# A change to a kernel

A Trainium2 kernel in Tile. Each change is traced through the code before it is run; then its result is given, and at the end why.

## The inputs

From the reference program:

~~~python
D_MODEL = 1024
BATCH = 1
SEQ = 1024
DEPTH = 1
HG_HEADS = 8
HG_KEY_DIM = 128
HG_VAL_DIM = D_MODEL // HG_HEADS
HG_KEY = HG_HEADS * HG_KEY_DIM
HG_VAL = HG_HEADS * HG_VAL_DIM
HG_CHUNK = 64
SG_GROUPS = 8
SG_GROUP_DIM = 64
SG_WIDTH = SG_GROUPS * SG_GROUP_DIM
SG_CHUNK = 128
FFN_HIDDEN = ((8 * D_MODEL // 3 + 255) // 256) * 256
PLE_DIM = 256
EPS = 1e-6
IN_SPLITS = (HG_KEY, HG_KEY, HG_KEY, HG_VAL, HG_VAL, SG_WIDTH, SG_WIDTH, D_MODEL, D_MODEL)
N_IN = HG_KEY * 3 + HG_VAL * 2 + SG_WIDTH * 2 + D_MODEL * 2
kernel_name = "hgrn2_gmlp_gated_hybrid_encoder"
_drawn_inputs = setup_inputs
def setup_inputs(seed: int = 0) -> dict:
    key = jax.random.key(seed)
    ks = jax.random.split(key, 24)
    f32 = jnp.float32
    def nrm(k, shape, scale):
        return jax.random.normal(k, shape, f32) * scale
    def gain(k, shape):
        return 1.0 + 0.05 * jax.random.normal(k, shape, f32)
    return {
        "x": nrm(ks[0], (BATCH, SEQ, D_MODEL), 1.0),
        "p": nrm(ks[1], (DEPTH, BATCH, SEQ, PLE_DIM), 1.0),
        "norm_mix_pre": gain(ks[2], (DEPTH, D_MODEL)),
        "w_in": nrm(ks[3], (DEPTH, D_MODEL, N_IN), D_MODEL ** -0.5),
        "lb_gamma_fwd": nrm(ks[4], (DEPTH, HG_KEY), 0.1),
        "lb_gamma_bwd": nrm(ks[5], (DEPTH, HG_KEY), 0.1),
        "hg_norm": gain(ks[6], (DEPTH, HG_VAL)),
        "sg_w": nrm(ks[7], (DEPTH, SG_GROUPS, SG_CHUNK, SG_CHUNK), SG_CHUNK ** -0.5),
        "sg_b": gain(ks[8], (DEPTH, SG_GROUPS, SG_CHUNK)),
        "sg_ln_g": gain(ks[9], (DEPTH, SG_WIDTH)),
        "sg_ln_b": nrm(ks[10], (DEPTH, SG_WIDTH), 0.02),
        "w_a": nrm(ks[11], (DEPTH, HG_VAL, D_MODEL), HG_VAL ** -0.5),
        "w_b": nrm(ks[12], (DEPTH, SG_WIDTH, D_MODEL), SG_WIDTH ** -0.5),
        "w_out": nrm(ks[13], (DEPTH, D_MODEL, D_MODEL), D_MODEL ** -0.5),
        "norm_mix_post": gain(ks[14], (DEPTH, D_MODEL)),
        "norm_ffn_pre": gain(ks[15], (DEPTH, D_MODEL)),
        "w_gate": nrm(ks[16], (DEPTH, D_MODEL, FFN_HIDDEN), D_MODEL ** -0.5),
        "w_up": nrm(ks[17], (DEPTH, D_MODEL, FFN_HIDDEN), D_MODEL ** -0.5),
        "w_down": nrm(ks[18], (DEPTH, FFN_HIDDEN, D_MODEL), FFN_HIDDEN ** -0.5),
        "norm_ffn_post": gain(ks[19], (DEPTH, D_MODEL)),
        "w_ple": nrm(ks[20], (DEPTH, PLE_DIM, D_MODEL), PLE_DIM ** -0.5),
        "w_ple_gate": nrm(ks[21], (DEPTH, D_MODEL, D_MODEL), D_MODEL ** -0.5),
    }
def setup_inputs(seed=0):
    import zlib
    import numpy as np
    out = dict(_drawn_inputs(seed))
    spreads = {}
    factors = {'sg_ln_b': 5.571}
    for name, (base, spread) in spreads.items():
        noise = np.random.default_rng([zlib.crc32(name.encode()), seed]).standard_normal(out[name].shape)
        drawn = base * np.exp(spread * noise) if base else spread * noise
        out[name] = __import__('jax').numpy.asarray(drawn.astype(out[name].dtype))
    for name, factor in factors.items():
        out[name] = (out[name] * factor).astype(out[name].dtype)
    return out
~~~

## The kernel

This version passes the check below.

~~~python
from contextlib import ExitStack
import numpy as np
import concourse.bass as bass
import concourse.tile as tile
from concourse import mybir
from concourse._compat import with_exitstack
F32 = mybir.dt.float32
F32R = mybir.dt.float32r
U8 = mybir.dt.uint8
AF = mybir.ActivationFunctionType
ALU = mybir.AluOpType
PSUM = bass.MemoryType.PSUM
DRAM = bass.MemoryType.DRAM
P = 128
T = 1024
D = 1024
NT = T // P
KD = D // P
H = 8
NH = 512
SGW = 512
SGG = 8
SGE = 64
FFN = 2816
NF = FFN // P
EPS = 1e-6
TINY = float(np.finfo(np.float32).tiny)
LEVELS = [1, 2, 4, 8, 16, 32, 64]
@with_exitstack
def kernel_body(ctx: ExitStack, tc: tile.TileContext, a: dict, out: bass.AP):
    nc = tc.nc
    base = ctx.enter_context(tc.tile_pool(name="base", bufs=1))
    small = ctx.enter_context(tc.tile_pool(name="small", bufs=3))
    big = ctx.enter_context(tc.tile_pool(name="big", bufs=8))
    rawp = ctx.enter_context(tc.tile_pool(name="raw", bufs=2))
    whlp = ctx.enter_context(tc.tile_pool(name="whl", bufs=2))
    dram = ctx.enter_context(tc.tile_pool(name="dram", bufs=1, space=DRAM))
    psum = ctx.enter_context(tc.tile_pool(name="psum", bufs=1, space=PSUM))
    PS_BUFS = {"mm": 3, "sc": 2, "tr": 1, "st": 1, "o": 1}
    wide = ["mm", "sc", "mm", "st", "mm", "sc"]
    wide_at = [0]
    def ps_tile(tag):
        return psum.tile([P, NH], F32, name=f"ps_{tag}", tag=tag, bufs=PS_BUFS[tag])
    def ps_any():
        tag = wide[wide_at[0] % len(wide)]
        wide_at[0] += 1
        return ps_tile(tag)
    def phase(name, bufs=1):
        pool = tc.tile_pool(name=name, bufs=bufs, reuse_waits="tile")
        return pool, pool.__enter__()
    def close(*pools):
        for pool in pools:
            pool.__exit__(None, None, None)
    def t2(pool, role, bufs=2):
        return pool.tile([P, NH], F32, name=role, tag=role, bufs=bufs)
    def sm(role, w=1):
        return small.tile([P, w], F32, name=role, tag=role)
    v_d = dram.tile([H, P, NT, P], F32, name="v_d")
    m0_d = dram.tile([KD, P, T], F32, name="m0_d")
    sig_d = dram.tile([KD, P, T], F32, name="sig_d")
    at_d = dram.tile([H, P, T], F32, name="at_d")
    x2_d = dram.tile([NT, P, D], F32, name="x2_d")
    pw_d = dram.tile([NT, P, D], F32, name="pw_d")
    ident = base.tile([P, P], F32, name="ident")
    vec = base.tile([P, 6, 8], F32, name="vec")
    gmix, gffn = vec[:, 4], vec[:, 3]
    expo = base.tile([P, 8], F32, name="expo")
    nc.gpsimd.memset(expo, -0.5)
    def rstd_from(role, ssq, w, scale):
        v = sm(role + "v", w)
        nc.vector.tensor_scalar(out=v, in0=ssq, scalar1=scale, scalar2=EPS, op0=ALU.mult, op1=ALU.add)
        r = sm(role + "r", w)
        nc.gpsimd.tensor_tensor(out=r, in0=v, in1=expo[:, 0:w], op=ALU.pow)
        return r
    def rms(role, pieces):
        s2 = sm(role + "2", 2)
        for n, (junk, src) in enumerate(pieces):
            nc.scalar.activation(junk, src, AF.Square, accum_out=s2[:, n:n + 1])
        ssq = sm(role + "1")
        nc.vector.tensor_tensor(out=ssq, in0=s2[:, 0:1], in1=s2[:, 1:2], op=ALU.add)
        return rstd_from(role, ssq, 1, 1.0 / D)
    def split_into(hi, lo, src, eng=None):
        nc.scalar.activation(hi, src, AF.Copy)
        (eng or nc.vector).tensor_tensor(out=lo, in0=src, in1=hi.bitcast(F32), op=ALU.subtract)
    def load_split(src, shape, eng=None, pool=None, rpool=None):
        raw = (rpool or rawp).tile([P] + shape, F32, name="raw", tag="raw")
        nc.sync.dma_start(raw, src)
        hl = (pool or whlp).tile([P, 2] + shape, F32R, name="whl", tag="whl")
        split_into(hl[:, 0], hl[:, 1], raw, eng)
        return hl
    PASSES = ((0, 0), (0, 1), (1, 0))
    def mm3(ps, lhs, rhs, nk):
        n = nk * len(PASSES)
        i = 0
        for k in range(nk):
            for lp, rp in PASSES:
                nc.tensor.matmul(ps, lhsT=lhs(lp, k), rhs=rhs(rp, k), start=(i == 0), stop=(i == n - 1))
                i += 1
    def new_fm(name):
        return [[big.tile([P, 4, NH], F32R, name=f"{name}{p}{g}", tag="big") for g in range(2)] for p in range(2)]
    def fm_rhs(fm):
        return lambda p, k: fm[p][k // 4][:, k % 4, :]
    def fm_lhs(fm, col):
        return lambda p, k: fm[p][k // 4][:, k % 4, col * P:(col + 1) * P]
    def to_fm(fm, col, src, gvec, tags=("tr", "tr")):
        for g in range(2):
            s = src(g)
            tp = ps_tile(tags[g])
            for i in range(4):
                nc.tensor.transpose(tp[:, i * P:(i + 1) * P], s[:, i * P:(i + 1) * P], ident)
            hi = fm[0][g][:, :, col * P:(col + 1) * P]
            lo = fm[1][g][:, :, col * P:(col + 1) * P]
            gs = [gvec[:, 4 * g + i:4 * g + i + 1] for i in range(4)]
            for i in range(4):
                nc.scalar.activation(hi[:, i], tp[:, i * P:(i + 1) * P], AF.Identity, scale=gs[i])
            for i in range(4):
                nc.vector.scalar_tensor_tensor(
                    out=lo[:, i], in0=tp[:, i * P:(i + 1) * P], scalar=gs[i], in1=hi[:, i].bitcast(F32),
                    op0=ALU.mult, op1=ALU.subtract)
    c_p01, p01 = phase("p01")
    c_sgu, sgu = phase("sgu")
    masks = p01.tile([P, len(LEVELS), P], U8, name="masks")
    c_x, p0x = phase("p0x", 3)
    c_r, p0r = phase("p0r", 2)
    c_w, p0w = phase("p0w", 6)
    c_t, p0t = phase("p0t", 2)
    vn = sgu.tile([P, NT, SGW], F32, name="vn")
    u = sgu.tile([P, NT, SGW], F32, name="u")
    lng = sgu.tile([P, SGW], F32, name="lng")
    lnb = sgu.tile([P, SGW], F32, name="lnb")
    wst = sgu.tile([P, SGG, P], F32, name="wst")
    sgb = sgu.tile([P, SGG], F32, name="sgb")
    xs = {}
    def load_x(t):
        xs[t] = p0x.tile([P, D], F32, name="xt", tag="xt")
        for e in range(2 if t == 0 else 1):
            es = slice(e * NH, (e + 1) * NH) if t == 0 else slice(0, D)
            nc.sync.dma_start(xs[t][:, es], a["x"][t, :, es])
    load_x(0)
    nc.sync.dma_start(vec, a["vec"])
    nc.sync.dma_start(ident, a["ident"])
    lbt = p01.tile([P, 2, 8], F32, name="lbt")
    oml = p01.tile([P, 2, 8], F32, name="oml")
    tml = p01.tile([P, 2, 8], F32, name="tml")
    gam = vec[:, 0:2]
    e0 = p01.tile([P, 2, 8], F32, name="e0")
    nc.vector.tensor_tensor(out=e0, in0=gam, in1=gam, op=ALU.subtract)
    nc.scalar.activation(e0, e0, AF.Exp)
    rs = p01.tile([P, 2, 8], F32, name="rs")
    nc.vector.reciprocal(out=rs, in_=e0)
    nc.vector.tensor_tensor(out=rs, in0=e0, in1=rs, op=ALU.mult)
    nc.vector.tensor_tensor(out=lbt, in0=rs, in1=rs, op=ALU.subtract)
    nc.vector.tensor_scalar(out=oml, in0=lbt, scalar1=-1.0, scalar2=1.0, op0=ALU.mult, op1=ALU.add)
    nc.vector.tensor_scalar(out=tml, in0=lbt, scalar1=-1.0, scalar2=TINY, op0=ALU.mult, op1=ALU.add)
    hT = [new_fm("hTa"), new_fm("hTb")]
    def norm_x(t):
        xt = xs[t]
        junk = [t2(p0t, "junk", 1) for _ in range(2)]
        r = rms("r", [(junk[e], xt[:, e * NH:(e + 1) * NH]) for e in range(2)])
        nc.vector.tensor_scalar(out=xt, in0=xt, scalar1=r, scalar2=None, op0=ALU.mult)
        to_fm(hT[t // 4], t % 4, lambda g: xt[:, g * NH:(g + 1) * NH], gmix, ("sc", "sc"))
    def ev_v(t, ps):
        g = u[:, t]
        nc.scalar.activation(g, ps, AF.Gelu)
    def layer_norm(t):
        g = u[:, t]
        st = sm("bn", 6)
        nc.vector.bn_stats(out=st, in_=g)
        mv = sm("mean", 2)
        nc.vector.bn_aggr(out=mv, in_=st)
        r = rstd_from("ln", mv[:, 1:2], 1, 1.0)
        c = t2(p0t, "c", 1)
        nc.vector.tensor_scalar(out=c, in0=g, scalar1=mv[:, 0:1], scalar2=r, op0=ALU.subtract, op1=ALU.mult)
        nc.gpsimd.tensor_tensor(out=c, in0=c, in1=lng, op=ALU.mult)
        nc.gpsimd.tensor_tensor(out=vn[:, t], in0=c, in1=lnb, op=ALU.add)
    def ev_i(half):
        def f(t, ps):
            s = t2(p0t, "vs", 2)
            nc.scalar.activation(s, ps, AF.Copy)
            nc.sync.dma_start(v_d[half * 4:half * 4 + 4, :, t, :].rearrange("h p v -> p h v"),
                              s.rearrange("p (h v) -> p h v", h=4))
        return f
    def ev_u(t, ps):
        nc.scalar.activation(u[:, t], ps, AF.Gelu)
    def load_tm(gi, kk):
        return load_split(a["w_tm"][gi, kk], [2, NH], nc.gpsimd if kk % 2 else nc.vector, p0w, p0r if kk % 2 else None)
    def tm_group(w, per_tile, ahead=None):
        for t in range(NT):
            ps = ps_tile(("mm", "st", "mm", "o", "mm")[t % 5]) if ahead is x_ahead else ps_any()
            mm3(ps, fm_lhs(hT[t // 4], t % 4), lambda p, k: w[k // 2][:, p, k % 2, :], KD)
            if ahead is not None:
                ahead(t)
            per_tile(t, ps)
    w = [load_tm(0, 0), load_tm(0, 1)]
    load_x(1)
    norm_x(0)
    w += [load_tm(0, 2), load_tm(0, 3)]
    load_x(2)
    norm_x(1)
    def x_ahead(t):
        if t + 3 < NT:
            load_x(t + 3)
        if t == 0:
            nc.sync.dma_start(lng, a["sg_ln_g"].partition_broadcast(P))
            nc.sync.dma_start(lnb, a["sg_ln_b"].partition_broadcast(P))
        if t + 2 < NT:
            norm_x(t + 2)
    tm_group(w, ev_v, x_ahead)
    w = [load_tm(1, kk) for kk in range(4)]
    nc.sync.dma_start(wst, a["wst"])
    nc.sync.dma_start(sgb, a["sgb"])
    mf = p0x.tile([P, len(LEVELS), P], F32, name="mf", tag="xt")
    nc.sync.dma_start(mf, a["masks"])
    nc.vector.tensor_copy(masks, mf)
    tm_group(w, ev_i(0), layer_norm)
    w = [load_tm(2, kk) for kk in range(4)]
    tm_group(w, ev_u)
    for g in range(SGG):
        ps = ps_any()
        es = slice(g * SGE, (g + 1) * SGE)
        pv = ps.rearrange("p (c e) -> p c e", e=SGE)
        nc.tensor.matmul(pv, lhsT=wst[:, g, :], rhs=vn[:, :, es], start=True, stop=True)
        nc.vector.scalar_tensor_tensor(out=u[:, :, es], in0=pv, scalar=sgb[:, g:g + 1], in1=u[:, :, es],
                                       op0=ALU.add, op1=ALU.mult)
    w = [load_tm(3, kk) for kk in range(4)]
    tm_group(w, ev_i(1))
    close(c_t, c_w, c_r, c_x)
    c_b, p1b = phase("p1b")
    c_t, p1t = phase("p1t", 2)
    bT = [p1b.tile([P, 4, T], F32R, name=f"bT{p}") for p in range(2)]
    for j in range(KD):
        wg = load_split(a["w_fm"][40 + j], [KD, P], nc.gpsimd)
        wb = load_split(a["w_b"][j], [4, P])
        m0 = p1t.tile([P, T], F32, name="m0", tag="m0")
        gates = []
        for n in range(2):
            ps = ps_any()
            mm3(ps, lambda p, k: wg[:, p, k, :], fm_rhs(hT[n]), KD)
            s = t2(p1t, "gb", 3)
            nc.scalar.activation(s, ps, AF.Sigmoid)
            gates.append(s)
        if j == 0:
            for t in range(NT):
                tp = ps_any()
                for i in range(4):
                    nc.tensor.transpose(tp[:, i * P:(i + 1) * P], u[:, t, i * P:(i + 1) * P], ident)
                split_into(bT[0][:, :, t * P:(t + 1) * P], bT[1][:, :, t * P:(t + 1) * P],
                           tp.rearrange("p (k t) -> p k t", k=4))
        for n in range(2):
            ps = ps_any()
            mm3(ps, lambda p, k: wb[:, p, k, :], lambda p, k: bT[p][:, k, n * NH:(n + 1) * NH], 4)
            nc.vector.tensor_tensor(out=m0[:, n * NH:(n + 1) * NH], in0=ps, in1=gates[n], op=ALU.mult)
        nc.sync.dma_start(m0_d[j], m0)
    close(c_t, c_b, c_sgu)
    c_hg, hg = phase("hg")
    c_t, t1 = phase("s1t", 2)
    class Head:
        pass
    def view(t, off, dims):
        tv = t[:]
        return bass.AP(tv.tensor, tv.offset + off, [list(tv.ap[0])] + dims)
    def proj(s, h, kinds):
        for kind in kinds:
            blk = {"q": 0, "f": 8, "b": 16, "g": 32}[kind] + h
            if kind == "q":
                s.q = hg.tile([P, T], F32, name="q", bufs=2)
            elif kind == "g":
                s.zg = hg.tile([P, T], F32, name="zg", bufs=2)
                s.v = hg.tile([P, NT, P], F32, name="v", bufs=2)
                nc.sync.dma_start(s.v, v_d[h])
            elif kind == "f":
                s.F = hg.tile([P, 2, T], F32, name="F")
                s.X = hg.tile([P, T], F32, name="X", bufs=3)
                s.Y = hg.tile([P, T], F32, name="Y", bufs=2)
            w = load_split(a["w_fm"][blk], [KD, P], nc.gpsimd)
            for n in range(2):
                ns = slice(n * NH, (n + 1) * NH)
                ps = ps_tile("mm")
                mm3(ps, lambda p, k: w[:, p, k, :], fm_rhs(hT[n]), KD)
                if kind in ("q", "g"):
                    dst = s.q if kind == "q" else s.zg
                    sg = t2(t1, "sq")
                    nc.scalar.activation(sg, ps, AF.Sigmoid)
                    nc.vector.tensor_tensor(out=dst[:, ns], in0=ps, in1=sg, op=ALU.mult)
                else:
                    d = 0 if kind == "f" else 1
                    om = oml[:, d, h:h + 1]
                    Fd = s.F[:, 1 - d, ns]
                    sg = t2(t1, "sk")
                    nc.scalar.activation(sg, ps, AF.Sigmoid, scale=-1.0)
                    nc.scalar.activation(Fd, ps, AF.Sigmoid)
                    sv = sg.rearrange("p (t h) -> p t h", h=2)
                    for par in range(2):
                        dst = (s.X if par == d else s.Y).rearrange("p (t h) -> p t h", h=2)
                        nc.scalar.activation(dst[:, n * NH // 2:(n + 1) * NH // 2, par], sv[:, :, par],
                                             AF.Identity, scale=om)
                    nc.vector.tensor_scalar(out=Fd, in0=Fd, scalar1=om, scalar2=tml[:, d, h:h + 1],
                                            op0=ALU.mult, op1=ALU.max)
                    nc.vector.tensor_scalar(out=Fd, in0=Fd, scalar1=lbt[:, d, h:h + 1], scalar2=None, op0=ALU.add)
    def scores(h, s):
        q, X, Y, F = s.q, s.X, s.Y, s.F
        QA = hg.tile([P, 2, T], F32, name="QA", bufs=2)
        ks = hg.tile([P, T], F32, name="ks")
        SC = hg.tile([P, NT, P], F32, name="SC", bufs=2)
        for d in range(2):
            nc.vector.tensor_tensor(out=QA[:, d], in0=q, in1=F[:, d], op=ALU.mult)
        nc.vector.tensor_tensor(out=ks, in0=X, in1=Y, op=ALU.add)
        for g in range(2):
            sp = ps_tile("sc")
            for i in range(4):
                cs = slice((4 * g + i) * P, (4 * g + i + 1) * P)
                nc.tensor.matmul(sp[:, i * P:(i + 1) * P], lhsT=ks[:, cs], rhs=q[:, cs], start=True, stop=True)
            nc.scalar.activation(SC[:, 4 * g:4 * g + 4], sp.rearrange("p (c t) -> p c t", c=4), AF.Copy)
        for li, m in enumerate(LEVELS):
            nb = T // m
            cb = P // (2 * m)
            def level(g):
                sp = ps_tile("sc")
                for i in range(4):
                    c = 4 * g + i
                    nc.tensor.matmul(
                        sp[:, i * P:(i + 1) * P], lhsT=X[:, c * P:(c + 1) * P],
                        rhs=view(QA, c * P, [[2 * m, cb], [T + m, 2], [1, m]]), start=True, stop=True)
                return sp
            def merge(g, sp):
                nc.vector.copy_predicated(
                    SC[:, 4 * g:4 * g + 4], masks[:, li, None, :].broadcast_to([P, 4, P]),
                    sp.rearrange("p (c t) -> p c t", c=4))
            sp0 = level(0)
            merge(0, sp0)
            sp1 = level(1)
            qd = [[T + m, 2], [2 * m, nb // 2], [1, m]]
            nc.vector.tensor_tensor(out=view(QA, 0, qd), in0=view(QA, 0, qd),
                                    in1=view(F, 1, [[nb - 1, 2], [2, nb // 2], [0, m]]), op=ALU.mult)
            X2 = hg.tile([P, T], F32, name="X", bufs=3)
            mid = [[4 * m, nb // 4], [1, 2 * m]]
            nc.scalar.activation(view(X2, m, mid), view(Y, m, mid), AF.Copy)
            for off, foff in ((0, nb + 1), (3 * m, 2)):
                dims = [[4 * m, nb // 4], [1, m]]
                nc.gpsimd.tensor_tensor(out=view(X2, off, dims), in0=view(X, off, dims),
                                        in1=view(F, foff, [[4, nb // 4], [0, m]]), op=ALU.mult)
            mid = [[4 * m, nb // 4], [m, 2], [1, m]]
            nc.gpsimd.tensor_tensor(out=view(Y, m, mid), in0=view(X, m, mid),
                                    in1=view(F, 0, [[4, nb // 4], [nb + 3, 2], [0, m]]), op=ALU.mult)
            X = X2
            merge(1, sp1)
            F2 = hg.tile([P, 2, nb // 2], F32, name=f"F{2 * m}", bufs=2 if m == 64 else 1)
            Fv = F.rearrange("p d (b h) -> p d b h", h=2)
            nc.vector.tensor_tensor(out=F2, in0=Fv[:, :, :, 0], in1=Fv[:, :, :, 1], op=ALU.mult)
            F = F2
        s.QA, s.SC, s.X, s.Y, s.F = QA, SC, X, Y, F
    def outputs(h, s):
        QA, SC, X, Y, F, v = s.QA, s.SC, s.X, s.Y, s.F, s.v
        S = hg.tile([P, 2, NT - 1, P], F32, name="S")
        orders = [list(range(NT - 1)), list(range(NT - 1, 0, -1))]
        prev = [None, None]
        for g0 in range(0, NT - 1, 4):
            for d in range(2):
                cs = orders[d][g0:g0 + 4]
                n = len(cs)
                tp = ps_tile("tr")
                for i, c in enumerate(cs):
                    src = X if c % 2 == d else Y
                    nc.tensor.transpose(tp[:, i * P:(i + 1) * P], src[:, c * P:(c + 1) * P], ident)
                kt = hg.tile([P, 4, P], F32, name="kt", bufs=2)
                nc.scalar.activation(kt[:, 0:n], tp[:, 0:n * P].rearrange("p (c t) -> p c t", c=n), AF.Copy)
                up = ps_tile("st")
                for i, c in enumerate(cs):
                    nc.tensor.matmul(up[:, i * P:(i + 1) * P], lhsT=kt[:, i], rhs=v[:, c], start=True, stop=True)
                for i, c in enumerate(cs):
                    uv = up[:, i * P:(i + 1) * P]
                    if prev[d] is None:
                        nc.vector.tensor_copy(S[:, d, c - d], uv)
                    else:
                        nc.vector.scalar_tensor_tensor(
                            out=S[:, d, c - d], in0=S[:, d, prev[d] - d], scalar=F[:, 1 - d, c:c + 1], in1=uv,
                            op0=ALU.mult, op1=ALU.add)
                    prev[d] = c
        for g in range(2):
            op = ps_tile("o")
            ssq = sm("os", 4)
            for i in range(4):
                c = 4 * g + i
                cs = slice(c * P, (c + 1) * P)
                terms = [(SC[:, c], v[:, c])]
                if c > 0:
                    terms.append((QA[:, 1, cs], S[:, 0, c - 1]))
                if c < NT - 1:
                    terms.append((QA[:, 0, cs], S[:, 1, c]))
                for j, (l, r) in enumerate(terms):
                    nc.tensor.matmul(op[:, i * P:(i + 1) * P], lhsT=l, rhs=r, start=(j == 0), stop=(j == len(terms) - 1))
            on = t2(t1, "on")
            for i in range(4):
                nc.scalar.activation(on[:, i * P:(i + 1) * P], op[:, i * P:(i + 1) * P], AF.Square,
                                     accum_out=ssq[:, i:i + 1])
            r = rstd_from("o", ssq, 4, 1.0 / P)
            for i in range(4):
                nc.scalar.activation(on[:, i * P:(i + 1) * P], op[:, i * P:(i + 1) * P], AF.Identity, scale=r[:, i:i + 1])
            tp = ps_tile("tr")
            for i in range(4):
                nc.tensor.transpose(tp[:, i * P:(i + 1) * P], on[:, i * P:(i + 1) * P], ident)
            gs = slice(g * NH, (g + 1) * NH)
            nc.vector.scalar_tensor_tensor(out=on, in0=tp, scalar=vec[:, 2, h:h + 1], in1=s.zg[:, gs],
                                           op0=ALU.mult, op1=ALU.mult)
            nc.sync.dma_start(at_d[h, :, gs], on)
    def gate_a(n):
        for j in range(KD):
            w = load_split(a["w_fm"][24 + j], [KD, P], nc.gpsimd)
            ps = ps_tile("mm")
            mm3(ps, lambda p, k: w[:, p, k, :], fm_rhs(hT[n]), KD)
            sg = t2(t1, "sq")
            nc.scalar.activation(sg, ps, AF.Sigmoid)
            nc.sync.dma_start(sig_d[j, :, n * NH:(n + 1) * NH], sg)
    cur = Head()
    proj(cur, 0, "qfb")
    for h in range(H):
        nxt = Head()
        scores(h, cur)
        proj(cur, h, "g")
        outputs(h, cur)
        if h + 1 < H:
            proj(nxt, h + 1, "qfb")
        cur = nxt
    gate_a(0)
    gate_a(1)
    close(c_t, c_hg, c_p01)
    c_t, t3 = phase("s3t", 1)
    c_m, mx = phase("mix")
    gpost = mx.tile([P, D], F32, name="gpost")
    nc.sync.dma_start(gpost, a["norm_mix_post"].partition_broadcast(P))
    wo = []
    h2T = [None, None]
    def load_A(n, A, heads):
        for h in heads:
            raw = t2(t3, "xr", 2)
            nc.sync.dma_start(raw, at_d[h, :, n * NH:(n + 1) * NH])
            split_into(A[0][h // 4][:, h % 4, :], A[1][h // 4][:, h % 4, :], raw)
    def merge_half(n, A):
        ns = slice(n * NH, (n + 1) * NH)
        M = [[mx.tile([P, 4, NH], F32R, name=f"M{p}{g}") for g in range(2)] for p in range(2)]
        for j in range(KD):
            w = load_split(a["w_a"][j], [KD, P])
            ps = ps_any()
            mm3(ps, lambda p, k: w[:, p, k, :], fm_rhs(A), KD)
            sg = t2(t3, "sg", 2)
            nc.sync.dma_start(sg, sig_d[j, :, ns])
            m0 = t2(t3, "m0", 1)
            nc.sync.dma_start(m0, m0_d[j, :, ns])
            nc.vector.tensor_tensor(out=sg, in0=ps, in1=sg, op=ALU.mult)
            nc.gpsimd.tensor_tensor(out=sg, in0=sg, in1=m0, op=ALU.add)
            split_into(M[0][j // 4][:, j % 4, :], M[1][j // 4][:, j % 4, :], sg)
            if n == 0:
                load_A(1, A1, [j])
                if j >= 2:
                    load_wo(j - 2)
        return M
    def load_wo(k):
        raw = rawp.tile([P, D], F32, name="raw", tag="raw")
        nc.sync.dma_start(raw, a["w_out"][k])
        w = mx.tile([P, 2, D], F32R, name=f"wo{k}")
        split_into(w[:, 0], w[:, 1], raw, nc.gpsimd)
        wo.append(w)
    def mix_half(n, M):
        h2T[n] = new_fm(f"h2T{n}")
        for tl in range(4):
            t = 4 * n + tl
            pss = []
            for e in range(2):
                ps = ps_any()
                mm3(ps, fm_lhs(M, tl), lambda p, k: wo[k][:, p, e * NH:(e + 1) * NH], KD)
                pss.append(ps)
            y = [t2(t3, "y", 4) for e in range(2)]
            r = rms("r", list(zip(y, pss)))
            xr = []
            for e in range(2):
                es = slice(e * NH, (e + 1) * NH)
                x = t2(t3, "xr", 2)
                nc.sync.dma_start(x, a["x"][t, :, es])
                nc.vector.scalar_tensor_tensor(out=y[e], in0=pss[e], scalar=r, in1=gpost[:, es],
                                               op0=ALU.mult, op1=ALU.mult)
                nc.vector.tensor_tensor(out=y[e], in0=y[e], in1=x, op=ALU.add)
                nc.sync.dma_start(x2_d[t, :, es], y[e])
                xr.append(x)
            r = rms("r", list(zip(xr, y)))
            for e in range(2):
                nc.vector.tensor_scalar(out=y[e], in0=y[e], scalar1=r, scalar2=None, op0=ALU.mult)
            to_fm(h2T[n], tl, lambda g: y[g], gffn, ("tr", "o"))
    A0 = new_fm("A0")
    load_A(0, A0, range(H))
    A1 = new_fm("A1")
    M = merge_half(0, A0)
    load_wo(6)
    load_wo(7)
    mix_half(0, M)
    M = merge_half(1, A1)
    wp = [load_split(a["w_ple"][e], [2, NH], nc.gpsimd) for e in range(2)]
    for n in range(4):
        raw = t3.tile([P, 2, 2 * P], F32, name="xr", tag="xr", bufs=2)
        nc.sync.dma_start(raw, a["pT"][n])
        pT = [t3.tile([P, 2, 2 * P], F32R, name="y", tag="y", bufs=4) for _ in range(2)]
        split_into(pT[0], pT[1], raw)
        for tl in range(2):
            for e in range(2):
                ps = ps_any()
                mm3(ps, lambda p, k: pT[p][:, k, tl * P:(tl + 1) * P], lambda p, k: wp[e][:, p, k, :], 2)
                s = t2(t3, "sg", 2) if e else t2(t3, "m0", 1)
                nc.scalar.activation(s, ps, AF.Copy)
                nc.sync.dma_start(pw_d[2 * n + tl, :, e * NH:(e + 1) * NH], s)
    mix_half(1, M)
    close(c_m, c_t)
    c_f, fp = phase("ffn")
    c_w, s4w = phase("s4w", 3)
    c_r, s4r = phase("s4r", 2)
    c_t, t4 = phase("s4t", 2)
    gfp = fp.tile([P, D], F32, name="gfp")
    acc = [fp.tile([P, D], F32, name=f"acc{t}") for t in range(NT)]
    def new_act():
        return fp.tile([P, 2, T], F32R, name="act", tag="act", bufs=4)
    def gate_up_w(f, eng=None):
        return load_split(a["w_gate"][f], [KD, P], eng), load_split(a["w_up"][f], [KD, P])
    def gate_up(wg, wu, act, n):
        ns = slice(n * NH, (n + 1) * NH)
        pg = ps_any()
        mm3(pg, lambda p, k: wg[:, p, k, :], fm_rhs(h2T[n]), KD)
        pu = ps_any()
        mm3(pu, lambda p, k: wu[:, p, k, :], fm_rhs(h2T[n]), KD)
        s = t2(t4, "si")
        nc.scalar.activation(s, pg, AF.Silu)
        nc.vector.tensor_tensor(out=s, in0=pu, in1=s, op=ALU.mult)
        split_into(act[:, 0, ns], act[:, 1, ns], s)
    def load_wd(f):
        return load_split(a["w_down"][f], [D], nc.gpsimd, s4w, s4r)
    def down_tile(t, acts, wds, first):
        for e in range(2):
            es = slice(e * NH, (e + 1) * NH)
            ps = ps_any()
            mm3(ps, lambda p, k: acts[k][:, p, t * P:(t + 1) * P], lambda p, k: wds[k][:, p, es], len(acts))
            if first:
                nc.scalar.activation(acc[t][:, es], ps, AF.Copy)
            else:
                nc.vector.tensor_tensor(out=acc[t][:, es], in0=ps, in1=acc[t][:, es], op=ALU.add)
    def gate_up_tile(f):
        acts[f] = new_act()
        w = gate_up_w(f, nc.gpsimd)
        for n in range(2):
            gate_up(*w, acts[f], n)
    acts = {0: new_act(), 1: new_act()}
    for n in range(2):
        for f in range(2):
            gate_up(*gate_up_w(f), acts[f], n)
    def down(g, first=False, then=None):
        fs = (2 * g, 2 * g + 1)
        wds = [load_wd(f) for f in fs]
        for t in range(NT):
            down_tile(t, [acts[f] for f in fs], wds, first)
            if then is not None:
                then(t)
    for g in range(NF // 2 - 1):
        gate_up_tile(2 * g + 2)
        if g < NF // 2 - 2:
            down(g, g == 0)
        gate_up_tile(2 * g + 3)
    down(NF // 2 - 2)
    nc.sync.dma_start(gfp, a["norm_ffn_post"].partition_broadcast(P))
    wpg = []
    for k in range(KD):
        raw = s4r.tile([P, D], F32, name="raw", tag="raw")
        nc.sync.dma_start(raw, a["w_ple_gate"][k])
        w = big.tile([P, 2, D], F32R, name=f"wpg{k}", tag="big")
        split_into(w[:, 0], w[:, 1], raw, nc.gpsimd if k % 2 else nc.vector)
        wpg.append(w)
    x3T = {}
    def resid(t):
        xr = [t2(t4, "xr") for e in range(2)]
        junk = [t2(t4, "junk", 1) for e in range(2)]
        r = rms("r", [(junk[e], acc[t][:, e * NH:(e + 1) * NH]) for e in range(2)])
        for e in range(2):
            es = slice(e * NH, (e + 1) * NH)
            nc.sync.dma_start(xr[e], x2_d[t, :, es])
            nc.vector.scalar_tensor_tensor(out=acc[t][:, es], in0=acc[t][:, es], scalar=r, in1=gfp[:, es],
                                           op0=ALU.mult, op1=ALU.mult)
            nc.vector.tensor_tensor(out=acc[t][:, es], in0=acc[t][:, es], in1=xr[e], op=ALU.add)
        xT = fp.tile([P, 2, KD, P], F32R, name="xT", tag="act", bufs=4)
        for g in range(2):
            tp = ps_tile("tr")
            for i in range(4):
                nc.tensor.transpose(tp[:, i * P:(i + 1) * P], acc[t][:, (4 * g + i) * P:(4 * g + i + 1) * P], ident)
            tv = tp.rearrange("p (k t) -> p k t", k=4)
            split_into(xT[:, 0, 4 * g:4 * g + 4], xT[:, 1, 4 * g:4 * g + 4], tv)
        x3T[t] = xT
    def gate_out(t, pieces):
        xT = x3T[t]
        for e in range(2):
            es = slice(e * NH, (e + 1) * NH)
            pr = t2(t4, "pr")
            nc.sync.dma_start(pr, pw_d[t, :, es])
            ps = ps_any()
            mm3(ps, lambda p, k: xT[:, p, k, :], lambda p, k: wpg[k][:, p, es], KD)
            s = t2(t4, "si")
            w = NH // pieces
            for n in range(pieces):
                ws = slice(n * w, (n + 1) * w)
                ds = slice(e * NH + n * w, e * NH + (n + 1) * w)
                nc.scalar.activation(s[:, ws], ps[:, ws], AF.Sigmoid)
                nc.vector.tensor_tensor(out=s[:, ws], in0=s[:, ws], in1=pr[:, ws], op=ALU.mult)
                nc.vector.tensor_tensor(out=s[:, ws], in0=s[:, ws], in1=acc[t][:, ds], op=ALU.add)
                nc.sync.dma_start(out[t * P:(t + 1) * P, ds], s[:, ws])
    down(NF // 2 - 1, then=lambda t: resid(t) if t < 2 else None)
    for t in range(NT):
        if t + 2 < NT:
            resid(t + 2)
        gate_out(t, 2 if t == NT - 1 else 1)
    close(c_t, c_r, c_w, c_f)
def _level_masks():
    s = np.arange(P)[:, None]
    t = np.arange(P)[None, :]
    m = [((s // (2 * b) == t // (2 * b)) & (s // b != t // b)) for b in LEVELS]
    return np.ascontiguousarray(np.stack(m, axis=1).astype(np.float32))
def kernel(**inputs):
    import concourse.bacc as bacc
    from concourse.bass_utils import run_bass_kernel_spmd
    i = {k: np.asarray(v) for k, v in inputs.items()}
    def fm_blocks(w):
        k, n = w.shape
        return w.reshape(k // P, P, n // P, P).transpose(2, 1, 0, 3)
    def per_part(v):
        return v.reshape(-1, P).T
    win = i["w_in"][0]
    k2 = 2048 + 1024
    fm = np.concatenate([win[:, 0:k2], win[:, 6144:7168], win[:, 4096:5120], win[:, 7168:8192]], axis=1)
    tm = np.concatenate([win[:, 5632:6144], win[:, 3072:3584], win[:, 5120:5632], win[:, 3584:4096]], axis=1)
    vec = np.zeros((P, 6, 8), np.float32)
    for n, name in enumerate(["lb_gamma_fwd", "lb_gamma_bwd", "hg_norm", "norm_ffn_pre", "norm_mix_pre"]):
        vec[:, n] = per_part(i[name][0])
    arrays = {
        "x": i["x"][0].reshape(NT, P, D),
        "ident": np.eye(P, dtype=np.float32),
        "masks": _level_masks(),
        "vec": vec,
        "norm_mix_post": i["norm_mix_post"][0],
        "norm_ffn_post": i["norm_ffn_post"][0],
        "sg_ln_g": i["sg_ln_g"][0],
        "sg_ln_b": i["sg_ln_b"][0],
        "wst": i["sg_w"][0].transpose(2, 0, 1),
        "sgb": i["sg_b"][0].T,
        "w_fm": fm_blocks(fm),
        "w_tm": tm.reshape(4, 2, P, 4, NH).transpose(3, 0, 2, 1, 4),
        "w_a": fm_blocks(i["w_a"][0]),
        "w_b": fm_blocks(i["w_b"][0]),
        "w_out": i["w_out"][0].reshape(KD, P, D),
        "w_gate": fm_blocks(i["w_gate"][0]),
        "w_up": fm_blocks(i["w_up"][0]),
        "w_down": i["w_down"][0].reshape(NF, P, D),
        "w_ple": i["w_ple"][0].reshape(2, P, 2, NH).transpose(2, 1, 0, 3),
        "pT": i["p"][0, 0].T.reshape(2, P, 4, 2 * P).transpose(2, 1, 0, 3),
        "w_ple_gate": i["w_ple_gate"][0].reshape(KD, P, D),
    }
    nc = bacc.Bacc("TRN2", target_bir_lowering=False, num_devices=1)
    feeds, aps = {}, {}
    for name, arr in arrays.items():
        arr = np.ascontiguousarray(arr)
        feeds[f"in_{name}_dram"] = arr
        aps[name] = nc.dram_tensor(f"in_{name}_dram", arr.shape, mybir.dt.from_np(arr.dtype), kind="ExternalInput").ap()
    out = nc.dram_tensor("out_0_dram", (T, D), F32, kind="ExternalOutput").ap()
    with tile.TileContext(nc, schedule_with_timeline_sim=True) as tc:
        kernel_body(tc, aps, out)
    r = run_bass_kernel_spmd(nc, [feeds], core_ids=[0])
    return r.results[0]["out_0_dram"].reshape(1, T, D)
~~~

## The check

Each version is built for the chip and then run in the instruction-level simulator with its race detector on. The run must end, and the outputs must be finite and agree with the reference within bounds. A version can fail by a data race, a semaphore race, a deadlock, NaN or inf, wrong values, a read of memory that it has not written, or a refusal by the build. The simulator fills memory that was never written with NaN and refuses most reads of bytes that still belong to an earlier tile. Tile gives a tile its slot at its first write; tiles of one tag take their slots in the order in which the code first writes them, while other ready work may be reordered; a deadlock over slots is found when the kernel is built.

## Change 1, to the kernel above

~~~diff
--- before.py
+++ after.py
@@ -60,7 +60,6 @@
     sig_d = dram.tile([KD, P, T], F32, name="sig_d")
     at_d = dram.tile([H, P, T], F32, name="at_d")
     x2_d = dram.tile([NT, P, D], F32, name="x2_d")
-    pw_d = dram.tile([NT, P, D], F32, name="pw_d")
     ident = base.tile([P, P], F32, name="ident")
     vec = base.tile([P, 6, 8], F32, name="vec")
     gmix, gffn = vec[:, 4], vec[:, 3]
@@ -493,19 +492,6 @@
     load_wo(7)
     mix_half(0, M)
     M = merge_half(1, A1)
-    wp = [load_split(a["w_ple"][e], [2, NH], nc.gpsimd) for e in range(2)]
-    for n in range(4):
-        raw = t3.tile([P, 2, 2 * P], F32, name="xr", tag="xr", bufs=2)
-        nc.sync.dma_start(raw, a["pT"][n])
-        pT = [t3.tile([P, 2, 2 * P], F32R, name="y", tag="y", bufs=4) for _ in range(2)]
-        split_into(pT[0], pT[1], raw)
-        for tl in range(2):
-            for e in range(2):
-                ps = ps_any()
-                mm3(ps, lambda p, k: pT[p][:, k, tl * P:(tl + 1) * P], lambda p, k: wp[e][:, p, k, :], 2)
-                s = t2(t3, "sg", 2) if e else t2(t3, "m0", 1)
-                nc.scalar.activation(s, ps, AF.Copy)
-                nc.sync.dma_start(pw_d[2 * n + tl, :, e * NH:(e + 1) * NH], s)
     mix_half(1, M)
     close(c_m, c_t)
     c_f, fp = phase("ffn")
@@ -569,6 +555,8 @@
         w = big.tile([P, 2, D], F32R, name=f"wpg{k}", tag="big")
         split_into(w[:, 0], w[:, 1], raw, nc.gpsimd if k % 2 else nc.vector)
         wpg.append(w)
+    wp = [load_split(a["w_ple"][e], [2, NH], nc.gpsimd) for e in range(2)]
+    pT = [load_split(a["pT"][n], [2, NH], nc.gpsimd, s4w, s4r) for n in range(2)]
     x3T = {}
     def resid(t):
         xr = [t2(t4, "xr") for e in range(2)]
@@ -592,8 +580,8 @@
         xT = x3T[t]
         for e in range(2):
             es = slice(e * NH, (e + 1) * NH)
-            pr = t2(t4, "pr")
-            nc.sync.dma_start(pr, pw_d[t, :, es])
+            pr = ps_any()
+            mm3(pr, lambda p, k: pT[t // 4][:, p, k, t % 4 * P:(t % 4 + 1) * P], lambda p, k: wp[e][:, p, k, :], 2)
             ps = ps_any()
             mm3(ps, lambda p, k: xT[:, p, k, :], lambda p, k: wpg[k][:, p, es], KD)
             s = t2(t4, "si")
@@ -652,7 +640,7 @@
         "w_up": fm_blocks(i["w_up"][0]),
         "w_down": i["w_down"][0].reshape(NF, P, D),
         "w_ple": i["w_ple"][0].reshape(2, P, 2, NH).transpose(2, 1, 0, 3),
-        "pT": i["p"][0, 0].T.reshape(2, P, 4, 2 * P).transpose(2, 1, 0, 3),
+        "pT": i["p"][0, 0].T.reshape(2, P, 2, NH).transpose(2, 1, 0, 3),
         "w_ple_gate": i["w_ple_gate"][0].reshape(KD, P, D),
     }
     nc = bacc.Bacc("TRN2", target_bir_lowering=False, num_devices=1)
~~~

### Trace

1. The diff, hunk by hunk:
- `pw_d` is removed, a DRAM tile of [8, 128, 1024].
- The block before `mix_half(1, M)` is removed. It held two `wp` loads in `whlp`, four `pT` pieces in `t3` (tags "xr" and "y"), sixteen `ps_any()` tiles, copies through tags "sg" and "m0", and stores to `pw_d`.
- After the `wpg` loop, `wp` (two tiles, `whlp`, tag "whl") and `pT` (two tiles, pool `s4w`, tag "whl", raw pieces from `s4r`) are loaded.
- In `gate_out`, `pr` becomes a PSUM tile from `ps_any()`, filled by `mm3` with nk=2. The "pr" tag of `t4` and its load vanish.
- On the host, "pT" becomes shape [2, 128, 2, 512].

2. Removed block. The only reader of `pw_d` was `nc.sync.dma_start(pr, pw_d[t, :, es])`, and that is gone too. Its waits included the store-to-load dependency through DRAM and the slot turns of "xr", "y", "sg" and "m0", of "whl" and "raw" (the `wp` loads) and of the PSUM tags. Every remaining user of those tags sets up its own tile, so no later line loses an ordering it needs. `ps_any()` was called 16 times there, and 16 mod 6 = 4, so the tag rotation shifts from that point. All tags still come from `wide`, so this needs a look only where several tiles are held at once.

3. Host layout. `i["p"][0, 0].T` is [256, 1024]. The reshape to (2, 128, 2, 512) and the transpose (2, 1, 0, 3) give [n, partition, k, token], with token n*512 + column. `gate_out` reads `pT[t // 4][:, p, k, t % 4 * P:(t % 4 + 1) * P]`. For t=0 this is n=0, columns 0 to 127; for t=3, n=0, columns 384 to 511; for t=7, n=1, columns 384 to 511, which are tokens 896 to 1023. Contraction rows are k*128 + partition, matching `w_ple` reshaped to (2, P, 2, NH). The values would be right.

4. Operand legality of `pr`. In `tensor_tensor(out=s[:, ws], in0=s[:, ws], in1=pr[:, ws], op=ALU.mult)`, `s` is in SBUF and `pr` in PSUM. The Trainium skill's PSUM page says a VectorE instruction may take at most one tensor input from PSUM, and this takes one. The output is fp32 in SBUF. The matmul is [128, 128] by [128, 512], one bank of 2048 bytes. Both lhs and rhs are F32R. Legal.

5. PSUM slots in `gate_out`. Each half takes two tiles, `pr` then `ps`. With the rotation mm, sc, mm, st, mm, sc, a pair can be (mm, sc), (mm, st), (mm, sc), or shifted by one as (sc, mm), (st, mm), (sc, mm). No pair is two tiles of the one-buffer "st". Two live tiles are always obtainable, and both are read by the same half's sigmoid and multiply. This does not block by itself.

6. `wp` in `whlp`. That pool has `bufs=2` for tag "whl". After the `wp` loads both slots are held to the last `gate_out`. Is `whlp` used afterwards? `gate_up_w` is called only from the initial loop and `gate_up_tile`, the last being `gate_up_tile(2 * g + 3)` with g=9, f=21, before `down(NF // 2 - 2)`. `load_wd` uses `s4w`. No later request arrives, so `wp` is not contested.

7. `pT` in `s4w`. The pool is opened by `phase("s4w", 3)`, so tag "whl" has three slots. `load_split(a["pT"][n], [2, NH], nc.gpsimd, s4w, s4r)` makes a tile [P, 2, 2, 512], 8192 bytes per partition. `load_wd(f)` makes [P, 2, 1024] in the same pool under the same tag, also 8192 bytes. The question is who asks for these three slots after `pT` is written.

8. First trips. `down(0, True)` writes wd0 and wd1; `down(1)` writes wd2 in the third slot, and wd3 once wd0 is done. A middle trip such as `down(5)` has wd10 and wd11, with the older pair ended by earlier matmuls. At `down(9)`, which is `down(NF // 2 - 2)`, wd18 and wd19 are written and read by all eight tiles. No earlier tile lives past its own group, so all these turns complete.

9. The new turn. Code order of first writes in the tag is now wd18, wd19, pT[0], pT[1], wd20, wd21. pT[0] and pT[1] take slots as they come free (wd17's slot, then wd18's, say). Then `down(NF // 2 - 1, ...)` is down(10) with fs = (20, 21), and `wds = [load_wd(f) for f in fs]`. wd20 takes the third slot when wd19 ends. The three slots now hold pT[0], pT[1], wd20. wd21 needs one of these released.

10. Which can be released? wd20 is read by `down_tile(t, ...)` for t = 0 to 7, whose `mm3` runs k=0 with wds[0] and k=1 with wds[1]. Its last reader is the t=7, e=1 matmul. Before it, the group for t=0, e=0 must be finished by three matmuls on wd21, since PSUM tiles pass on only after evacuation. So wd20 is not free before wd21 is written.

11. pT[0] is last read by the `pr` matmuls of `gate_out(3)`, pT[1] by those of `gate_out(7)`. Could these be brought forward? The `pr` matmuls need only `pT`, `wp` and a PSUM slot, so data alone does not hold them back. PSUM does. The tags "mm", "sc" and "st" have 3 + 2 + 1 = 6 buffers, while `down(10)` requests 8*2 = 16 tiles of these tags before `gate_out(0)` requests its first. Tiles of one tag are first written in code order. The 16 are 2 full rotations and 4 more, so every tag has more down tiles than buffers: at least 7 for "mm" against 3, 5 for "sc" against 2, 2 for "st" against 1. At most three, two and one of them can begin with wd20 at k=0; none can be read out by `nc.vector.tensor_tensor(out=acc[t][:, es], in0=ps, ...)` before its k=1 matmuls on wd21. No `pr` tile can therefore get a PSUM slot ahead of wd21.

12. The same holds by data for the rest of `gate_out(0)` to `gate_out(3)`: their `ps` matmuls read `x3T[t]`, which `resid(t)` builds from `acc[t]` after down(10). The cycle is: wd21's write waits for pT[0]'s release; that waits for the `pr` matmuls of `gate_out(3)`; those wait for PSUM slots held by down(10) tiles; those wait for wd21. No bufs override is passed in `load_split`, and `s4w` is not reopened, so nothing breaks it.

13. Remaining places. `s4r` has two "raw" slots; each raw is dead after its split, so raw of pT and wd pass in turn. Space shrinks by the removed "pr" tag and gains no tag. The name `wp` and `pT` are bound before `gate_out` is called. `ident` and `x3T` usage is unchanged.

14. Weighing. The values, operands and layout check out, so only the slot cycle of steps 9 to 12 counts, and it follows from a count of three slots against four live tiles on every schedule. It should be met when the kernel is built, before any instruction is simulated. The forecast is a deadlock over the "whl" slots of `s4w`.

Verdict before the run: it deadlocks (chance of passing: 3 in 100).

### Result

The version deadlocked.

~~~text
DeadlockException: Deadlock detected!
Tile xr_13113 (needed by I-13126, InstDMACopy from kernel.py::567) is waiting for a slot of tag 'xr' (without tag= or offset=, a tile's tag is its name) of pool 's4t' (bufs=2); all of that tag's slots are held by xr_13063, xr_13064.
Tile ps_mm_13163 (needed by I-13164, InstMatmult from kernel.py::96) is waiting for a slot of tag 'mm' of pool 'psum' (bufs=3); all of that tag's slots are held by ps_mm_13047, ps_mm_13097, ps_mm_13147.
Tile ps_sc_13171 (needed by I-13172, InstMatmult from kernel.py::96) is waiting for a slot of tag 'sc' of pool 'psum' (bufs=2); all of that tag's slots are held by ps_sc_13055, ps_sc_13105.
Tile ps_st_13203 (needed by I-13204, InstMatmult from kernel.py::96) is waiting for a slot of tag 'st' of pool 'psum' (bufs=1); all of that tag's slots are held by ps_st_13155.
Tile whl_13044 (needed by I-13045, InstActivation from kernel.py::82) is waiting for a slot of tag 'whl' (without tag= or offset=, a tile's tag is its name) of pool 's4w' (bufs=3); all of that tag's slots are held by whl_13029, whl_13034, whl_13039.
If the tiles on a line above must be live at the same time, raise bufs= for their tag or give some of them another tag.
  line 653, in kernel: with tile.TileContext(nc, schedule_with_timeline_sim=True) as tc:
~~~

## Trying a fix

Steps 9 to 12 found this fault. The message's `whl_13044` is wd21, needed by the split at line 82; `whl_13029`, `whl_13034` and `whl_13039` are pT[0], pT[1] and wd20, filling the three slots of `s4w`. The other four lines are tiles queued behind it.

~~~diff
--- before.py
+++ after.py
@@ -557,5 +557,4 @@
         wpg.append(w)
     wp = [load_split(a["w_ple"][e], [2, NH], nc.gpsimd) for e in range(2)]
-    pT = [load_split(a["pT"][n], [2, NH], nc.gpsimd, s4w, s4r) for n in range(2)]
     x3T = {}
     def resid(t):
@@ -595,4 +594,5 @@
                 nc.sync.dma_start(out[t * P:(t + 1) * P, ds], s[:, ws])
     down(NF // 2 - 1, then=lambda t: resid(t) if t < 2 else None)
+    pT = [load_split(a["pT"][n], [2, NH], nc.gpsimd, s4w, s4r) for n in range(2)]
     for t in range(NT):
         if t + 2 < NT:
~~~

The order in the tag becomes wd18, wd19, wd20, wd21, pT[0], pT[1]. Each newcomer needs only the tile three places earlier released; pT[1] waits for wd20, which ends with `down(10)` and never needs `gate_out`. No later tile asks for these slots, so both pT tiles may stay live. Space is unchanged, whereas a fourth buffer would add 8192 bytes per partition. The remaining risk is a fault in the PSUM `pr` path that the deadlock hid; its operands and layout check out. Chance of passing: 93 in 100.

The patched version passed the check.

The run confirms that the patched order builds and gives right values in the simulator; the patched version was not run on a chip. It was tested as a whole. The patch cures the fault: the cycle is gone, with every `bufs` as it was. It gives up an early split of `pT`, since pT[1]'s split now waits until weight 20 is done, at the end of `down(10)`. No other printed place needs mending.

## Why change 1 failed

The deciding rule is the check's: tiles of one tag are first written in code order, so a long-lived tile placed ahead of `load_wd` keeps its slot while the later weights queue. Before the change, `load_wd` was the only caller that used the "whl" tag of `s4w`. Each pair of weights ended with its own group, and nothing later had to run to free a slot.

On a chip. The build stops while the instructions are being ordered, so no program exists and nothing reaches a chip.

The trace in hindsight. The forecast was right, and steps 9 to 12 decided it; steps 9 to 11 hold. Step 12 reaches the right cycle but is loose on one point. `resid(0)` and `resid(1)` are called inside `down(10)` by `then`, so their `x3T` tiles do not wait for all of it. They still wait for `acc[0]` and `acc[1]`, whose sums need the matmuls on weight 21.

The recount agrees with step 11: 16 tiles in `down(10)` give 8 "mm", 5 or 6 "sc" and 2 or 3 "st", within the stated floors.

The patched version keeps the layout, the PSUM operand, the pairs of `ps_any` and the `wp` loads of steps 3 to 6, and its pass settles those doubts in the simulator. No second fault showed.

To carry over. When a long-lived tile is put into a rotating pool ahead of later loads of the same tag, count the tiles that must be live together against `bufs`, and check whether the long-lived tile's last reader comes after work that needs those later loads, PSUM buffers included.
